# A change to a kernel

A Trainium2 kernel in raw Bass. Each change is traced through the code before it is run; then its result is given, and at the end why.

## The inputs

From the reference program:

~~~python
D_MODEL = 1024
BATCH = 1
SEQ = 512
DEPTH = 2
N_A_LAYERS = DEPTH // 2
N_B_LAYERS = DEPTH - N_A_LAYERS
N_HEADS = 8
A_HEAD_DIM = 64
A_QK_WIDTH = N_HEADS * 2 * A_HEAD_DIM
A_V_WIDTH = N_HEADS * 2 * A_HEAD_DIM
B_GROUPS = ((128, 1), (512, 4), (2048, 16))
B_NUM_GROUPS = len(B_GROUPS)
B_HEAD_DIM = 64
B_QK_WIDTH = B_NUM_GROUPS * N_HEADS * B_HEAD_DIM
B_OUT_WIDTH = N_HEADS * B_HEAD_DIM
Q_BLOCK = 128
REL_BUCKETS = 32
REL_MAX_EXACT = 16
REL_MAX_DIST = 2048
MOE_GROUPS = 4
MOE_EXPERTS_PER_GROUP = 8
MOE_EXPERTS = MOE_GROUPS * MOE_EXPERTS_PER_GROUP
MOE_TOP_K = 2
MOE_HIDDEN = 512
MOE_BLOCK = 128
EPS = 1e-6
kernel_name = 'hybrid_yoco_diffattn_dilated_hmoe'
_drawn_inputs = setup_inputs
def setup_inputs(seed: int = 0) -> dict:
    key = jax.random.key(seed)
    ks = jax.random.split(key, 28)
    D = D_MODEL
    def nrm(k, shape, scale):
        return jax.random.normal(k, shape, jnp.float32) * scale
    def gain(k, shape):
        return 1.0 + 0.02 * jax.random.normal(k, shape, jnp.float32)
    return {
        'x': nrm(ks[0], (BATCH, SEQ, D), 1.0),
        'c': nrm(ks[1], (BATCH, D), 1.0),
        'rel_bias': nrm(ks[2], (REL_BUCKETS, N_HEADS), 0.5),
        'ada_w': nrm(ks[3], (DEPTH, D, 6 * D), 0.02),
        'ada_b': nrm(ks[4], (DEPTH, 6 * D), 0.02),
        'norm_attn': gain(ks[5], (DEPTH, D)),
        'norm_ffn': gain(ks[6], (DEPTH, D)),
        'a_w_qkv': nrm(ks[7], (N_A_LAYERS, D, 2 * A_QK_WIDTH + A_V_WIDTH), D ** -0.5),
        'a_q_norm': gain(ks[8], (N_A_LAYERS, A_HEAD_DIM)),
        'a_k_norm': gain(ks[9], (N_A_LAYERS, A_HEAD_DIM)),
        'a_lambda': nrm(ks[10], (N_A_LAYERS, 4, A_HEAD_DIM), 0.1),
        'a_subln': gain(ks[11], (N_A_LAYERS, 2 * A_HEAD_DIM)),
        'a_w_o': nrm(ks[12], (N_A_LAYERS, A_V_WIDTH, D), A_V_WIDTH ** -0.5),
        'kv_norm': gain(ks[13], (D,)),
        'kv_ada_w': nrm(ks[14], (D, 2 * D), 0.02),
        'kv_ada_b': nrm(ks[15], (2 * D,), 0.02),
        'kv_w': nrm(ks[16], (D, 2 * B_QK_WIDTH), D ** -0.5),
        'kv_k_norm': gain(ks[17], (B_NUM_GROUPS, B_HEAD_DIM)),
        'b_w_q': nrm(ks[18], (N_B_LAYERS, D, B_QK_WIDTH), D ** -0.5),
        'b_q_norm': gain(ks[19], (N_B_LAYERS, B_NUM_GROUPS, B_HEAD_DIM)),
        'b_w_o': nrm(ks[20], (N_B_LAYERS, B_OUT_WIDTH, D), B_OUT_WIDTH ** -0.5),
        'moe_w_group': nrm(ks[21], (DEPTH, D, MOE_GROUPS), D ** -0.5),
        'moe_b_group': nrm(ks[22], (DEPTH, MOE_GROUPS), 0.01),
        'moe_w_expert': nrm(ks[23], (DEPTH, D, MOE_EXPERTS), D ** -0.5),
        'moe_b_expert': nrm(ks[24], (DEPTH, MOE_EXPERTS), 0.01),
        'moe_w_gate': nrm(ks[25], (DEPTH, MOE_EXPERTS, D, MOE_HIDDEN), D ** -0.5),
        'moe_w_up': nrm(ks[26], (DEPTH, MOE_EXPERTS, D, MOE_HIDDEN), D ** -0.5),
        'moe_w_down': nrm(ks[27], (DEPTH, MOE_EXPERTS, MOE_HIDDEN, D), MOE_HIDDEN ** -0.5),
    }
def setup_inputs(seed=0):
    import zlib
    import numpy as np
    out = dict(_drawn_inputs(seed))
    spreads = {}
    factors = {'norm_attn': 7.802,
     'a_q_norm': 8.0,
     'a_k_norm': 6.35,
     'a_subln': 3.907,
     'kv_norm': 8.0,
     'kv_ada_b': 6.49,
     'kv_k_norm': 8.0,
     'b_q_norm': 8.0,
     'moe_b_group': 3.868,
     'moe_b_expert': 5.536}
    for name, (base, spread) in spreads.items():
        noise = np.random.default_rng([zlib.crc32(name.encode()), seed]).standard_normal(out[name].shape)
        drawn = base * np.exp(spread * noise) if base else spread * noise
        out[name] = jnp.asarray(drawn.astype(out[name].dtype))
    for name, factor in factors.items():
        out[name] = (out[name] * factor).astype(out[name].dtype)
    return out
~~~

## The kernel

This version passes the check below. Parts that the changes do not touch are left out, as marked.

~~~python
import math
from contextlib import ExitStack
import numpy as np
import concourse.bass as bass
from concourse import mybir
F32 = mybir.dt.float32
I32 = mybir.dt.int32
ALU = mybir.AluOpType
ACT = mybir.ActivationFunctionType
AX = mybir.AxisListType
ds = bass.ds
P = 128
D = 1024
S = 512
LAYERS = 2
KC = D // P
TC = S // P
H = 8
DH = 64
GROUPS = 3
BUCKETS, MAX_EXACT, MAX_DIST = 32, 16, 2048
NG, PER_G, E, HID = 4, 8, 32, 512
# ... lines 23 to 27 left out
HALF = 512
# ... lines 29 to 31 left out
C_ID, C_TRI, C_ONE = 0, 128, 256
# ... lines 33 to 91 left out
def block_order():
    mods = [("mod", 0, i) for i in range(N_MOD0)]
    order = mods[0:4] + [("kq", 0, 0), ("v", 0, 0)] + mods[4:7] + [("kq", 0, 1)] + mods[7:12] + [("v", 0, 1), ("kq", 0, 2)]
    order += mods[12:15] + [("kq", 0, 3)] + mods[15:17] + [("wo", 0, 0)] + mods[17:19] + [("wo", 0, 1)] + mods[19:]
# ... lines 96 to 149 left out
        self.eng, self.sem, self.base, self.n, self.it, self.per = eng, sem, 0, 0, 0, 0
# ... lines 151 to 161 left out
        self.sem, self.base = sem, base
    def __call__(self, value):
        return self.sem, value + self.base
def program(nc, t, const, masks, buckets, out):
    with ExitStack() as ctx:
# ... lines 167 to 173 left out
        X = sb("X", [P, TC * D])
        XN = sb("XN", [P, TC * D])
        HT = sb("HT", [P, KC * S])
        T = sb("T", [P, H * S])
        V = sb("V", [P, TC * GROUPS * HALF])
        W = sb("W", [P, 3840])
        C = sb("C", [P, C_END])
# ... lines 181 to 201 left out
        bank = [psum[:, 512 * i:512 * (i + 1)] for i in range(8)]
        tok_ov, dst_ov = (XN[:, OV_ROUNDS * E * i:OV_ROUNDS * E * (i + 1)].bitcast(I32) for i in range(2))
        gate_ov = XN[:, 2 * OV_ROUNDS * E:3 * OV_ROUNDS * E]
        ident, flip = C[:, C_ID:C_ID + P], V[:, 5376:5376 + P]
        tri, ones = C[:, C_TRI:C_TRI + P], C[:, C_ONE:C_ONE + P]
        x3 = X[:, :].rearrange("p (c n) -> p c n", c=TC)
        xn3 = XN[:, :].rearrange("p (c n) -> p c n", c=TC)
        ht3 = HT[:, :].rearrange("p (k s) -> p k s", k=KC)
        rw3 = rw[:, :].rearrange("p (k n) -> p k n", k=KC)
        vw = [D, GROUPS * HALF]
        val = [V[:, 0:TC * w].rearrange("p (c n) -> p c n", c=TC) for w in vw]
        T3 = T[:, :].rearrange("p (h s) -> p h s", h=H)
        mods, kvm = (modall[:, 0:48], modall[:, 64:112]), modall[:, 48:64]
        fb_d = dram("bias_scratch", [H, FALL])
        xn_d = [dram(f"xn_scratch{l}", [S, D]) for l in range(LAYERS)]
        ys_d = [dram(f"expert_rows{l}", [2 * S, D]) for l in range(LAYERS)]
        w_in = [sem(f"w_in{i}") for i in range(RING)]
        mod_pe, mod_part, mod_sum, half_sum = sem("mod_pe"), sem("mod_part"), sem("mod_sum"), sem("half_sum")
        mod_red, mod_col, half_red, half_col = sem("mod_red"), sem("mod_col"), sem("half_red"), sem("half_col")
        mod_ready = sem("mod_ready")
        const_in, x_in, vec_in, bias_in, col_in = sem("const_in"), sem("x_in"), sem("vec_in"), sem("bias_in"), sem("col_in")
        setup_pe, setup_dve, setup_act = sem("setup_pe"), sem("setup_dve"), sem("setup_act")
        fb_out, hank_in = sem("fb_out"), sem("hank_in")
        dve_s, act_s, pool_s = sem("dve_step"), sem("act_step"), sem("pool_step")
        out_done, rw_clear = sem("out_done"), sem("rw_clear")
        counts = dict(
            ss_ready=TC, rms_arg=TC, rms_root=TC, xn_ready=TC, xt_pe=KC, ht_ready=KC,
            proj_pe=UNITS0, proj_free=UNITS0, sq_ready=16, ms_pe=16, q_root=16, qk_pe=0, qk_t=0,
            s_pe=STEPS0, logits=STEPS0, exps=STEPS0, probs=STEPS0, pt_pe=STEPS0, pt=STEPS0,
            o_pe=STEPS0, o_out=STEPS0, sub_arg=4, sub_root=4, sub_ready=4, ot_pe=H, ot_ready=H,
            wo_pe=2 * TC, y_added=2 * TC, x_re_in=16, diag=2, gate_pe=2, gate_row=4,
            ss2=TC, arg2=TC, root2=TC, xn2=TC, xt2_pe=KC, ht2=KC // 2 + 1, ht2_v=KC // 2 + 2, xn_out=16,
            rw_in=96, route_pe=2, route_e=2, route_e_done=2, picked=3, rank_pe=3, ranks_read=1,
            tab_f=1, tab_pe=1, tok_ready=1, eid_ready=1, flag_ready=1, g_zero=1,
            xr_pe=2 * NB, xr_t=2 * NB - 1, gu_pe=2 * NB, silu=NB, hid=NB, hid_pe=NB, hid_t=NB, dn_pe=2 * NB,
            y_evac=2 * NB, scat_all=1, x_new=TC)
        turns = dict(gath=[16 * ((NB + 1) // 2), 16 * (NB // 2)], scat=[16 * ((NB + 1) // 2), 16 * (NB // 2)])
        sems = {n: sem(n) for n in counts}
        sems2 = {n: [sem(f"{n}{i}") for i in range(2)] for n in turns}
        rows_in = [sem(f"rows_in{c}") for c in range(TC)]
        t1_in, t1_pe, t1_copy = sem("t1_in"), sem("t1_pe"), sem("t1_copy")
        HTQ, HTP = (ring[:, i, :].rearrange("p (k s) -> p k s", k=KC) for i in (3, 4))
        work = ring[:, 4:6, :].rearrange("p a n -> p (a n)")
        N_TILES, N_STEPS = 24, 16
        SQ = [W[:, 2048 + S * i:2048 + S * (i + 1)] for i in range(2)]
        RS = W[:, 3072:3072 + S]
        PT = [[W[:, 1024 * i + S * hd:1024 * i + S * (hd + 1)] for hd in range(2)] for i in range(2)]
        PB = [work[:, 6144 + 1024 * i:6144 + 1024 * (i + 1)].rearrange("p (h c n) -> p h c n", h=2, c=2) for i in range(2)]
        NM, SM = (W[:, 3584 + 64 * i:3648 + 64 * i].rearrange("p (q h) -> p q h", h=H) for i in range(2))
        OU = XN[:, :].rearrange("p (k t n) -> p k t n", k=2, t=4)
        q_ht, htp = sem("q_ht"), sem("htp")
        P0 = [W[:, 1536 * j:1536 * j + 1024].rearrange("p (i n) -> p i n", i=2) for j in range(2)]
        PT0, SQ0, RS0 = W[:, 1024:1536], W[:, 1536:2048], W[:, 2048:2560]
        ACC = [W[:, 2560 + HALF * i:2560 + HALF * (i + 1)] for i in range(2)]
        OT0 = [V[:, 4096 + S * h:4096 + S * (h + 1)] for h in range(4)] + [HT[:, S * h:S * (h + 1)] for h in range(4)]
# ... lines 257 to 263 stand in the diff
        def tile0(h, kind):
            at = 512 * ((2 * h + kind) % 8)
            return X[:, at:at + 512]
        stat_pe, w_arg, w_exp, share, share_pe, o_t = (sem("stat_pe"), sem("w_arg"), sem("w_exp"), sem("share"),
                                                       sem("share_pe"), sem("o_t"))
        def kq_tile(n):
            at = 512 * (n % 12)
            return work[:, at:at + 512]
        def by_residue(a):
            return a.rearrange("p (r n) -> p n r", r=4)
        def in_order(a):
            return a.rearrange("p (n r) -> p r n", r=4)
        def residues(a):
            return a.rearrange("p (r n) -> p r n", r=4)
        sm = [dict(**{n: Signal(sems[n], l * k) for n, k in counts.items()},
                              **{n: [Signal(x, l * k[i]) for i, x in enumerate(sems2[n])] for n, k in turns.items()})
              for l in range(LAYERS)]
        ov_from_one = ["dn_pe", "xr_pe", "xr_t"]
        ov_names = ["w", "g", "xr_pe", "xr_t", "gu_pe", "silu", "hid", "hid_pe", "hid_t", "dn_pe", "y", "scat", "step",
                    "tab_f", "tab_pe", "tok", "step_dve", "step_tab"]
        ov = [dict(**{n: Signal(sem(f"ov_{n}_{l}"), int(n in ov_from_one)) for n in ov_names})
              for l in range(LAYERS)]
        LT = W[:, 2048:2560]
        def turn_bank(k):
            return bank[2 + k % 6]
        def slot(n):
            return ring[:, SLOT[n], :]
        half_in = [sem(f"half_in{i}") for i in range(2)]
        def half_slot(i):
            return ring[:, 5, 2048 * (i % 2):2048 * (i % 2 + 1)].rearrange("p (k n) -> p k n", k=KC)
        def slot3(n, k=KC):
            return slot(n).rearrange("p (k m) -> p k m", k=k)
        def arrived(eng, n):
            eng.wait_ge(w_in[SLOT[n]], ARRIVED[n])
        def by_pairs(a):
            return a.rearrange("(a p j) -> p a j", p=P, j=2)
        def expert_weights(l, e):
            g = t["moe_w_gate"][l, ds(e, 1)].rearrange("o (a p j) n -> p (o a) (j n)", p=P, j=2)
            u = t["moe_w_up"][l, ds(e, 1)].rearrange("o (a p j) n -> p (o a) (j n)", p=P, j=2)
            d = t["moe_w_down"][l, ds(e, 1)].rearrange("o (k p) n -> p (o k) n", p=P)
            return g, u, d
# ... lines 305 to 307 left out
        def _(sp):
# ... lines 309 to 337 left out
            def rows_back(l):
                sp.wait_ge(*sm[l]["scat_all"](1))
                for c in range(TC):
                    if c >= 3:
                        sp.wait_ge(*sm[l]["x_new"](c - 2))
                    at = V[:, (c % 3) * 2 * D:(c % 3 + 1) * 2 * D].rearrange("p (k n) -> p k n", k=2)
                    sp.dma_start(at, ys_d[l].rearrange("(k c p) n -> c p k n", k=2, p=P)[c]).then_inc(rows_in[c], 16)
            for l in range(LAYERS):
                for n, (kind, layer, i) in enumerate(ORDER):
# ... lines 347 to 355 left out
                    elif kind == "kq":
                        slot_free(n)
                        if l == 0:
                            parts = [(t["a_w_qkv"][0], D + 2 * P * i), (t["a_w_qkv"][0], 2 * P * i)]
# ... lines 360 to 399 left out
                            g, u, d = expert_weights(l, e)
                            sp.wait_ge(*ov[l]["dn_pe"](e + u0))
                            sp.dma_start(slot3(0, 4), g).then_inc(ov[l]["w"].sem, 16)
                            sp.dma_start(slot3(1, 4), u).then_inc(ov[l]["w"].sem, 16)
                            sp.dma_start(slot3(2, 4), d).then_inc(ov[l]["w"].sem, 16)
                    sp.wait_ge(*ov[l]["dn_pe"](OV_ROUNDS * E))
            rows_back(1)
            for c in range(TC):
                sp.wait_ge(*sm[1]["x_new"](c + 1))
                sp.dma_start(out[0, c * P:(c + 1) * P, :], x3[:, c, :]).then_inc(out_done, 16)
            sp.wait_ge(out_done, 16 * TC)
        @block.gpsimd
        def _(pool):
            step = Steps(pool, pool_s)
            pool.memset(rw3[:, :, NR:64], 0.0).then_inc(rw_clear, 1)
            pool.dma_start(x3, t["x"][0].rearrange("(c p) n -> p c n", p=P)).then_inc(x_in, 16)
            for o in ov:
                for sig in (o["dn_pe"], o["xr_pe"], o["xr_t"]):
                    pool.sem_inc(sig.sem, 1)
            pool.wait_ge(setup_dve, 6)
            pool.dma_start(fb_d, W[0:H, 0:FALL]).then_inc(fb_out, 16)
            pool.wait_ge(fb_out, 16)
            hankel = bass.AP(fb_d.tensor, 0, [[1, P], [FALL, H], [1, S]])
            pool.dma_start(V[:, 0:H * S].rearrange("p (h s) -> p h s", h=H), hankel).then_inc(hank_in, 16)
            for l in range(LAYERS):
                s, o = sm[l], ov[l]
                def gate_diag(to, cols):
                    pool.tensor_tensor(to, ident.unsqueeze(1).broadcast_to([P, KC, P]),
                                       cols.unsqueeze(2).broadcast_to([P, KC, P]), ALU.mult).then_inc(s["diag"].sem, 1)
                if l == 0:
                    pool.wait_ge(*s["s_pe"](STEPS0))
                    pool.dma_start(x3, t["x"][0].rearrange("(c p) n -> p c n", p=P)).then_inc(s["x_re_in"].sem, 16)
                    pool.wait_ge(mod_col, N_MOD0)
                    pool.wait_ge(*s["logits"](STEPS0))
                    pool.wait_ge(*s["proj_free"](UNITS0))
                else:
                    pool.wait_ge(*s["logits"](N_STEPS))
                gate_diag(ga_diag[l], mods[l][:, 16:24])
                for j in range(2):
                    pool.dma_start(rw3[:, j::2, 0:NG], t["moe_w_group"][l].rearrange("(a p j) n -> j p a n", p=P, j=2)[j]).then_inc(s["rw_in"].sem, 16)
                for j in range(2):
# ... lines 441 to 453 stand in the diff
                    hankel4 = bass.AP(fb_d.tensor, FDIST, [[1, P], [FALL, H], [1, P]])
                    pool.dma_start(XN[:, 1024:1024 + H * P].rearrange("p (h s) -> p h s", h=H), hankel4).then_inc(t1_in, 16)
                pool.wait_ge(*s["g_zero"](1))
                last_token, last_row = pool.to_reg(S - 1), pool.to_reg(2 * S - 1)
                def gather(rows, b, signal):
                    pool.indirect_dma_start(V[:, b * D:(b + 1) * D], None, xn_d[l],
                                            bass.IndirectOffsetOnAxis(ap=rows, axis=0),
                                            bounds_check=last_token, oob_is_err=False).then_inc(signal, 16)
                def scatter(rows, b, signal):
                    pool.indirect_dma_start(ys_d[l], bass.IndirectOffsetOnAxis(ap=rows, axis=0),
                                            HT[:, b * D:(b + 1) * D], None,
                                            bounds_check=last_row, oob_is_err=False).then_inc(signal, 16)
                def column(p):
                    return slice(COLS[p], COLS[p] + 1)
                pool.wait_ge(*s["tok_ready"](1))
                for p in range(2):
                    gather(tok[:, column(p)], p, s["gath"][p].sem)
                pool.wait_ge(*s["flag_ready"](1))
                for p in range(NB):
                    b = p % 2
                    if p + 2 < NB:
                        pool.wait_ge(*s["xr_pe"](p * 2 + 2))
                        gather(tok[:, column(p + 2)], b, s["gath"][b].sem)
                    pool.wait_ge(*s["y_evac"](p * 2 + 2))
                    scatter(dst[:, column(p)], b, s["scat"][b].sem)
                for b in range(2):
                    pool.wait_ge(*s["scat"][b](turns["scat"][b]))
                most = pool.value_load(flag[0:1, 0:1], min_val=0, max_val=S)
                with pool.If(most > 0):
                    main_step, step = step, Steps(pool, o["step"].sem)
                    pool.wait_ge(*o["tok"](OV_ROUNDS))
                    for b in range(OV_ROUNDS):
                        with pool.Fori(0, E) as e:
                            step.enter(e, 3)
                            u0 = b * E
                            pool.wait_ge(*o["xr_pe"](e * 2 + 2 * u0))
                            step(pool.tensor_copy(tokc[:, 0:1], tok_ov[:, ds(e + b * E, 1)]))
                            pool.tensor_tensor(pause[:, :], C[:, 0:1], C[:, 1:2], ALU.add)
                            step(pool.tensor_copy(gatec[:, :], gate_ov[:, ds(e + b * E, 1)]))
                            pool.tensor_tensor(pause[:, :], C[:, 0:1], C[:, 1:2], ALU.add)
                            gather(tokc[:, 0:1], 0, o["g"].sem)
# ... lines 495 to 503 left out
        def _(act):
# ... lines 505 to 520 left out
            for l in range(LAYERS):
                for i, src in enumerate((t["ada_b"][l, 3 * D:4 * D], t["ada_b"][l, 4 * D:5 * D], t["norm_ffn"][l])):
# ... lines 523 to 525 left out
            act.dma_start(V[0:BUCKETS + 1, 4096:4096 + FALL], buckets).then_inc(bias_in, 16)
            act.dma_start(V[0:BUCKETS, 4096 + FALL:4096 + FALL + H], t["rel_bias"]).then_inc(bias_in, 16)
# ... lines 528 to 531 left out
            for l in range(LAYERS):
                s, o = sm[l], ov[l]
                mod, scl = mods[l], scls[:, l]
# ... lines 535 to 544 left out
                for c in range(TC):
# ... lines 546 to 551 left out
                    junk = HT[:, 0:D] if l == 0 else W[:, 2048:2048 + D]
# ... lines 553 to 556 left out
                if l == 0:
# ... lines 558 to 611 left out
                    for n in range(UNITS0 + 6):
# ... lines 613 to 636 left out
                        if n == 28:
                            act.wait_ge(*s["gate_pe"](1))
# ... lines 639 to 643 left out
                else:
# ... lines 645 to 705 left out
                    act.activation(HT[0:H, 2048:3072], HT[0:H, 2048:3072], ACT.Exp).then_inc(w_exp, 1)
                if l == 1:
                    act.wait_ge(*s["gate_pe"](1))
# ... lines 709 to 711 left out
                def square(c):
                    act.wait_ge(*s["y_added"](TC + c + 1))
                    if c:
                        act.wait_ge(*s["ss2"](c))
                    act.activation(W[:, 1024:1024 + D], x3[:, c, :], ACT.Square,
# ... lines 717 to 731 left out
                act.wait_ge(*s["route_pe"](1))
# ... lines 733 to 737 left out
                act.wait_ge(*s["gate_pe"](2))
                for i in range(2):
                    act.activation(gf_row[:, HALF * i:HALF * (i + 1)], bank[5 + i], ACT.Identity).then_inc(s["gate_row"].sem, 1)
# ... lines 741 to 745 left out
                def rows_t(e, b):
                    for r in range(2 if e else 1):
# ... lines 748 to 750 left out
                        for q in range(4):
                            k = 4 * r + q
                            ins = act.activation(V[:, 2 * D + b * D + k * P:2 * D + b * D + (k + 1) * P],
# ... lines 754 to 756 left out
                def silu(e, b):
# ... lines 758 to 760 left out
                    act.activation(V[:, 4 * D + b * HALF:4 * D + (b + 1) * HALF], bank[2 + b][:, :],
# ... lines 762 to 772 left out
                with act.If(most > 0):
                    for bb in range(OV_ROUNDS):
                        with act.Fori(0, E) as e:
                            u0 = bb * E
                            for r in range(2):
                                act.wait_ge(*o["xr_pe"](e * 2 + (2 * u0 + r + 1)))
                                for q in range(4):
                                    k = 4 * r + q
                                    ins = act.activation(V[:, 2 * D + k * P:2 * D + (k + 1) * P],
# ... lines 782 to 785 left out
                            act.activation(V[:, 4 * D:4 * D + HALF], bank[2][:, :], ACT.Silu).then_inc(o["silu"].sem, 1)
        @block.vector
        def _(dve):
# ... lines 789 to 809 left out
            dve.memset(V[BUCKETS:BUCKETS + 1, 4096 + FALL:4096 + FALL + H], NEG).then_inc(setup_dve, 1)
# ... lines 811 to 813 left out
            for l in range(LAYERS):
                s, o = sm[l], ov[l]
                mod, scl = mods[l], scls[:, l]
                def mean_square(sq, arg, c):
                    dve.wait_ge(*sq(c + 1))
                    dve.tensor_scalar(small[:, 4 + c:5 + c], small[:, c:c + 1], 1.0 / D, EPS, ALU.mult, ALU.add).then_inc(arg.sem, 1)
# ... lines 820 to 861 left out
                if l == 0:
# ... lines 863 to 929 left out
                    for n in range(UNITS0 + 6):
# ... lines 931 to 947 left out
                        if n == 25:
                            dve.wait_ge(mod_col, N_MOD0)
                            scales(scl, 1, mod[:, 32:40], colF[:, 2 * KC:3 * KC])
                            for which, at, gain in ((2, kvm[:, 8:16], V_KN), (0, mods[1][:, 8:16], V_NA + KC)):
                                ins = scales(scls[:, 1], which, at, colV[:, gain:gain + KC])
                            ins.then_inc(mod_ready, 1)
                else:
# ... lines 955 to 1014 left out
                    e0, e1, za, zb = (HT[0:H, 2048 + S * i:2048 + S * (i + 1)].rearrange("p (n r) -> p n r", r=4)
# ... lines 1016 to 1040 left out
                for u in range(2 * TC):
                    hf, c = divmod(u, TC)
                    cols = slice(hf * HALF, (hf + 1) * HALF)
                    dve.wait_ge(*s["wo_pe"](u + 1))
                    step(dve.tensor_tensor(W[:, 0:HALF], bank[WO_BANKS[l][u]], ga_row[l][:, cols], ALU.mult))
                    dve.tensor_tensor(x3[:, c, cols], x3[:, c, cols], W[:, 0:HALF], ALU.add).then_inc(s["y_added"].sem, 1)
                    dve.wait_ge(*s["y_added"](u + 1))
                    if u == 5:
                        mean_square(s["ss2"], s["arg2"], 0)
                    if u == 6:
                        normalised(s["root2"], s["xn2"], 0, pairs=True)
                        for ch in (1, 2):
                            mean_square(s["ss2"], s["arg2"], ch)
                        for ch in (1, 2):
                            normalised(s["root2"], s["xn2"], ch, pairs=True)
                mean_square(s["ss2"], s["arg2"], 3)
                normalised(s["root2"], s["xn2"], 3, pairs=True)
                for k in range(1, KC, 2):
                    dve.wait_ge(*s["xt2_pe"](k + 1))
                    if k == 1:
                        dve.wait_ge(*s["wo_pe"](2 * TC))
                    dve.tensor_scalar(ht3[:, k, :], turn_bank(k), scl[:, 1, k:k + 1], mod[:, 24 + k:25 + k],
                                      ALU.mult, ALU.add).then_inc(s["ht2_v"].sem, 1)
                dve.wait_ge(*s["route_pe"](1))
                dve.tensor_copy(LT[64:P, :], bank[0][64:P, :]).then_inc(s["ht2_v"].sem, 1)
                dve.wait_ge(*s["route_pe"](2))
                dve.wait_ge(*s["rw_in"](96))
                A = 2 * TC
                LG = W[:, 0:TC * NR].rearrange("p (c n) -> p c n", c=TC)
                gl, el = LG[:, :, 0:NG], LG[:, :, NG:NR]
                EQ = W[:, 144:272].rearrange("p (c n) -> p c n", c=TC)
                EQG = W[:, 144:160].rearrange("p (c n) -> p c n", c=TC)
                OH = [W[:, 3072 + 128 * i:3200 + 128 * i].rearrange("p (c n) -> p c n", c=TC) for i in range(2)]
                OHS = W[:, 3072:3328].rearrange("p (a n) -> p a n", n=E)
                OHW = W[:, 0:2 * A * E].rearrange("p (a n) -> p a n", n=2 * E)
                EM = W[:, 528:656].rearrange("p (c n) -> p c n", c=TC)
                M3 = W[:, 656:784].rearrange("p (c n) -> p c n", c=TC)
                ranks = bank[1][:, 0:TC * E].rearrange("p (c n) -> p c n", c=TC)
                R2, OV = W[:, 3328:3456], W[:, 3456:3584]
                key, rank, base, extra = (W[:, 3584 + 32 * i:3616 + 32 * i] for i in range(4))
                at_slot, n_ge, at_row, over_by = (W[:, 3712 + 8 * i:3720 + 8 * i] for i in range(4))
                ov_row = W[:, 3744:3744 + A * OV_ROUNDS]
# ... lines 1083 to 1091 stand in the diff
                e21 = small2[:, 36:40]
                gsum, gw, den, p1 = small[:, 4:8], small[:, 8:12], small[:, 12:16], small[:, 16:20]
                pen = small[:, 20:36]
                pen3 = pen.rearrange("p (c n) -> p c n", c=TC)
                def over(a, n):
                    return a.unsqueeze(2).broadcast_to([P, TC, n])
                def per_chunk(a, n):
                    return a.unsqueeze(1).broadcast_to([P, TC, n])
                step(dve.tensor_tensor(LG, bank[1][:, 0:TC * NR].rearrange("p (c n) -> p c n", c=TC),
                                       per_chunk(rbias[:, :], NR), ALU.add))
                iog, ioe = per_chunk(C[:, C_IG:C_IG + NG], NG), per_chunk(C[:, C_IE:C_IE + E], E)
                step(dve.tensor_reduce(gmax, gl, AX.X, ALU.max))
                step(dve.tensor_tensor(EQG, gl, over(gmax, NG), ALU.is_equal))
                step(dve.tensor_tensor(EQG, EQG, iog, ALU.mult))
                step(dve.tensor_reduce(gidx, EQG, AX.X, ALU.min))
                step(dve.tensor_tensor(pen3, iog, over(gidx, NG), ALU.is_equal))
                dve.tensor_tensor(eg, gl, over(gmax, NG), ALU.subtract).then_inc(s["route_e"].sem, 1)
                step(dve.tensor_scalar(pen, pen, -NEG, NEG, ALU.mult, ALU.add))
                step(dve.tensor_tensor(EM.rearrange("p c (g n) -> p c g n", g=NG),
                                       el.rearrange("p c (g n) -> p c g n", g=NG),
                                       pen3.unsqueeze(3).broadcast_to([P, TC, NG, PER_G]), ALU.add))
                for i, (m, ix) in enumerate(((m1, i1), (m2, i2))):
                    step(dve.tensor_reduce(m, EM, AX.X, ALU.max))
                    step(dve.tensor_tensor(EQ, EM, over(m, E), ALU.is_equal))
                    step(dve.tensor_tensor(EQ, EQ, ioe, ALU.mult))
                    step(dve.tensor_reduce(ix, EQ, AX.X, ALU.min))
                    step(dve.tensor_tensor(OH[i], ioe, over(ix, E), ALU.is_equal))
                    if i == 0:
                        step(dve.scalar_tensor_tensor(EM, OH[0], 2 * NEG, EM, ALU.mult, ALU.add))
                dve.tensor_tensor(M3, OH[0], OH[1], ALU.add).then_inc(s["picked"].sem, 1)
                dve.tensor_tensor(e21, m2, m1, ALU.subtract).then_inc(s["route_e"].sem, 1)
                dve.wait_ge(*s["route_e_done"](1))
                step(dve.tensor_reduce(gsum, eg, AX.X, ALU.add))
                step(dve.reciprocal(gw, gsum))
                dve.wait_ge(*s["route_e_done"](2))
                step(dve.tensor_scalar(den, e21, 1.0, None, ALU.add))
                step(dve.reciprocal(p1, den))
                step(dve.tensor_tensor(gates[:, 0, :], p1, gw, ALU.mult))
                step(dve.tensor_tensor(gates[:, 1, :], gates[:, 0, :], e21, ALU.mult))
                def weigh(a, n):
                    return dve.tensor_tensor(a[:, :, n:2 * n], a[:, :, 0:n],
# ... lines 1133 to 1137 left out
                dve.wait_ge(*s["rank_pe"](1))
                total = bank[1][:, 4 * E:5 * E]
                dve.scalar_tensor_tensor(key, total, float(E), C[:, C_KEY:C_KEY + E], ALU.mult, ALU.add)
                step(dve.tensor_scalar(key_col, bank[1][0:E, 5 * E:5 * E + 1], float(E), C[0:E, C_KCOL:C_KCOL + 1], ALU.mult, ALU.add))
                dve.tensor_scalar(above, key[0:E, :], key_col, None, ALU.is_lt).then_inc(s["picked"].sem, 1)
                num = C[0:E, C_NUM:C_NUM + E]
                step(dve.tensor_scalar(below, key[0:E, :], key_col, None, ALU.is_gt))
                step(dve.tensor_reduce(rank_col, below, AX.X, ALU.add))
                dve.tensor_scalar(below, num, rank_col, C[0:E, C_NCOL:C_NCOL + 1], ALU.is_equal, ALU.mult).then_inc(s["picked"].sem, 1)
                dve.wait_ge(*s["rank_pe"](2))
# ... lines 1148 to 1158 left out
                dve.wait_ge(*s["rank_pe"](3))
# ... lines 1160 to 1173 left out
                step(dve.tensor_tensor(over_total, total, extra, ALU.subtract))
                dve.tensor_reduce(pen[:, 0:1], over_total, AX.X, ALU.max).then_inc(s["ranks_read"].sem, 1)
# ... lines 1176 to 1187 left out
                if l == 0:
# ... lines 1189 to 1191 left out
                    dve.tensor_tensor(T3[:, :, P:2 * P], T3[:, :, 0:P], every_head(XN[:, P:2 * P]), ALU.add)
                    dve.tensor_tensor(T3[:, :, 2 * P:3 * P], T3[:, :, 2 * P:3 * P], every_head(XN[:, 0:P]), ALU.add)
                dve.wait_ge(*s["xr_pe"](2))
                for q in range(4):
                    k = 4 + q
                    ins = dve.tensor_scalar(V[:, 2 * D + k * P:2 * D + (k + 1) * P], bank[1][:, q * P:(q + 1) * P],
                                            scl[:, 1, k:k + 1], mod[:, 24 + k:25 + k], ALU.mult, ALU.add)
                ins.then_inc(s["ht2_v"].sem, 1)
                def hidden(e, b):
                    dve.wait_ge(*s["silu"](e + 1))
                    dve.wait_ge(*s["gu_pe"](e * 2 + 2))
                    at = V[:, 4 * D + b * HALF:4 * D + (b + 1) * HALF]
                    dve.tensor_tensor(at, at, bank[4 + b][:, :], ALU.mult).then_inc(s["hid"].sem, 1)
                def hidden_t(e, b):
# ... lines 1206 to 1208 left out
                    dve.tensor_copy(V[:, 5 * D + b * HALF:5 * D + (b + 1) * HALF], bank[1][:, :]).then_inc(s["hid_t"].sem, 1)
                def y_out(p, b):
# ... lines 1211 to 1214 left out
                    for hf in range(2):
                        dve.wait_ge(*s["dn_pe"](p * 2 + hf + 1))
                        to = slice(b * D + hf * HALF, b * D + (hf + 1) * HALF)
                        dve.scalar_tensor_tensor(HT[:, to], bank[6 + hf], slot_gate[:, COLS[p]:COLS[p] + 1],
                                                 gf_row[:, hf * HALF:(hf + 1) * HALF], ALU.mult, ALU.mult).then_inc(s["y_evac"].sem, 1)
# ... lines 1220 to 1226 left out
                with dve.If(most > 0):
# ... lines 1228 to 1249 left out
                    for bb in range(OV_ROUNDS):
                        with dve.Fori(0, E) as e:
# ... lines 1252 to 1254 left out
                            at = V[:, 4 * D:4 * D + HALF]
                            dve.tensor_tensor(at, at, bank[4][:, :], ALU.mult).then_inc(o["hid"].sem, 1)
                            dve.wait_ge(*o["hid_pe"](e + (u0 + 1)))
                            dve.tensor_copy(V[:, 5 * D:5 * D + HALF], bank[1][:, :]).then_inc(o["hid_t"].sem, 1)
                            dve.wait_ge(*o["dn_pe"](e + (u0 + 1)))
                            for hf in range(2):
                                dve.scalar_tensor_tensor(HT[:, hf * HALF:(hf + 1) * HALF], bank[6 + hf], gatec[:, 0:1],
                                                         gf_row[:, hf * HALF:(hf + 1) * HALF], ALU.mult, ALU.mult).then_inc(o["y"].sem, 1)
                for c in range(TC):
                    dve.wait_ge(rows_in[c], 16 * (l + 1))
                    r0 = V[:, (c % 3) * 2 * D:(c % 3) * 2 * D + D]
                    r1 = V[:, (c % 3) * 2 * D + D:(c % 3 + 1) * 2 * D]
# ... lines 1267 to 1280 left out
        def _(pe):
# ... lines 1282 to 1286 left out
            rel = V[0:BUCKETS + 1, 4096 + FALL:4096 + FALL + H]
            pe.matmul(bank[2][0:H, :], rel, V[0:BUCKETS + 1, 4096:4096 + 512], start=True, stop=True)
            pe.matmul(bank[3][0:H, 0:3 * P], rel, V[0:BUCKETS + 1, 4608:4608 + 3 * P], start=True, stop=True).then_inc(setup_pe, 1)
            def mod_reduce(i):
# ... lines 1291 to 1296 left out
                for j in range(4):
                    by_two = slice(2 * P * (j // 2) + j % 2, 2 * P * (j // 2 + 1), 2)
                    ins = pe.matmul(bank[6][:, 4 * i + j:4 * i + j + 1], acc[:, by_two if 6 <= i < 10 else slice(j * P, (j + 1) * P)],
                                    C[:, C_32:C_32 + 1] if i < 4 else ones[:, 0:1], start=True, stop=True)
# ... lines 1301 to 1315 left out
            for l in range(LAYERS):
                s, o = sm[l], ov[l]
                if l == 0:
# ... lines 1319 to 1402 left out
                    for n in range(UNITS0 + 6):
# ... lines 1404 to 1407 left out
                        if n == 1:
                            pe.wait_ge(hank_in, 16)
                            for h in range(H):
                                if h >= 2:
                                    pe.wait_ge(setup_act, 1 + h)
                                pe.matmul(bank[(5, 7)[h % 2]], flip, V[:, h * S:(h + 1) * S], start=True,
# ... lines 1414 to 1435 left out
                        elif n == 28:
# ... lines 1437 to 1440 left out
                            for i in range(2):
                                ins = pe.matmul(bank[3 + i], ones, ga_diag[0][:, 4 * i:4 * i + 4, :], start=True, stop=True)
                            ins.then_inc(s["gate_pe"].sem, 1)
# ... lines 1444 to 1457 left out
                    for u in (6, 7):
                        pe.wait_ge(*s["y_added"](u - 5))
                        out_part(u, range(0, 8))
                else:
# ... lines 1462 to 1469 left out
                    def half_reduce(u):
# ... lines 1471 to 1474 left out
                        for i in HALVES_AT[u]:
                            at = 4 * N_MOD0 + 2 * i
                            pe.wait_ge(half_sum, i + 1)
                            for j in range(2):
                                ins = pe.matmul(bank[6][:, at + j:at + j + 1], HALF_ACC[i % 4][:, slice(j, 2 * P, 2) if 4 <= i < 12 else slice(j * P, (j + 1) * P)],
                                                ones[:, 0:1], start=True, stop=True)
# ... lines 1481 to 1598 left out
                    for i in range(2):
                        ins = pe.matmul(bank[6 + i], ones, ga_diag[1][:, 4 * i:4 * i + 4, :], start=True, stop=True)
                    ins.then_inc(s["gate_pe"].sem, 1)
# ... lines 1602 to 1604 left out
                    for hp in range(4):
                        if hp >= 2:
                            pe.wait_ge(o_t, hp - 1)
                        for i in range(2):
                            ins = pe.matmul(bank[(4, 0)[hp % 2] + i], W[0:H, 2560 + hp * P:2560 + (hp + 1) * P],
                                            HT[0:H, 2048 + S * i:2048 + S * (i + 1)], start=True, stop=True)
# ... lines 1611 to 1614 left out
                    for u in range(2 * TC):
                        hf, c = divmod(u, TC)
                        if u >= 4:
                            pe.wait_ge(*s["y_added"]((1, 2, 5, 6)[u - 4]))
                        for k in range(4):
                            ins = pe.matmul(bank[WO_BANKS[1][u]], ht3[:, k, c * P:(c + 1) * P], w3[:, k, hf * HALF:(hf + 1) * HALF],
                                            start=(k == 0), stop=(k == 3))
                        ins.then_inc(s["wo_pe"].sem, 1)
                def stay_warm(n):
                    for _ in range(n):
                        pe.matmul(bank[7], ones, C[:, 0:512], start=True, stop=True)
                pe.wait_ge(*s["y_added"](6))
                pe.wait_ge(*s["xn2"](3))
                for k in range(6):
                    for c in range(3):
                        pe.transpose(turn_bank(k)[:, c * P:(c + 1) * P], xn3[:, c, k * P:(k + 1) * P], ident)
                pe.wait_ge(*s["xn2"](TC))
                for k in range(KC):
                    if k == 6:
                        pe.wait_ge(*s["ht2"](1))
                    if k == 7:
                        pe.wait_ge(*s["ht2_v"](1))
                    for c in (range(3, 4) if k < 6 else range(TC)):
                        ins = pe.transpose(turn_bank(k)[:, c * P:(c + 1) * P], xn3[:, c, k * P:(k + 1) * P], ident)
                    ins.then_inc(s["xt2_pe"].sem, 1)
                pe.wait_ge(*s["rw_in"](96))
                pe.wait_ge(rw_clear, 1)
                pe.wait_ge(*s["y_added"](2 * TC))
                for j in range(KC // 2):
                    pe.wait_ge(*s["ht2"](j + 1))
                    pe.wait_ge(*s["ht2_v"](j + 1))
                    for i in range(2):
                        ins = pe.matmul(bank[0][64 * i:64 * (i + 1), :], rw3[:, 2 * j + i, :], ht3[:, 2 * j + i, :],
                                        start=(j == 0), stop=(j == KC // 2 - 1))
                ins.then_inc(s["route_pe"].sem, 1)
                pe.wait_ge(*s["ht2"](KC // 2 + 1))
                pe.wait_ge(*s["ht2_v"](KC // 2 + 1))
                for c in range(TC):
                    ins = pe.matmul(bank[1][:, c * NR:(c + 1) * NR], LT[:, c * P:(c + 1) * P], C[:, C_SEL:C_SEL + NR],
                                    start=True, stop=True)
                ins.then_inc(s["route_pe"].sem, 1)
# ... lines 1656 to 1662 stand in the diff
                for c in range(TC):
                    if c == 1:
                        pe.matmul(bank[1][:, E:TC * E], tri, m3[:, 1:TC, :], start=False, stop=False)
                    pe.matmul(bank[1][:, (c + 1) * E:(TC + 1) * E], ones, m3[:, c, :].unsqueeze(1).broadcast_to([P, TC - c, E]),
                              start=(c == 0), stop=(c == TC - 1))
                pe.matmul(bank[1][:, 0:E], tri, m3[:, 0, :], start=True, stop=True)
                for c in range(TC):
# ... lines 1670 to 1678 stand in the diff
                        ins = pe.matmul(bank[3 + i], XN[:, 2 * P:3 * P], XN[:, 1024 + S * i:1024 + S * (i + 1)],
                                        start=True, stop=True)
                    ins.then_inc(t1_pe, 1)
                stay_warm(3 if l == 0 else 5)
                ob = W[:, 432:432 + 4 * TC * NB].rearrange("p (a n) -> p a n", n=2 * NB)
                pe.wait_ge(*s["tab_f"](1))
                for a in range(2 * TC):
                    ins = pe.matmul(bank[2][:, 0:2 * NB], W[:, 2048 + a * P:2048 + (a + 1) * P], ob[:, a, :],
                                    start=(a == 0), stop=(a == 2 * TC - 1))
                ins.then_inc(s["tab_pe"].sem, 1)
                stay_warm(5)
                pe.wait_ge(*s["tok_ready"](1))
                pe.wait_ge(*s["ranks_read"](1))
                if l == 0:
                    pe.wait_ge(t1_copy, 2)
                m = AT["moe", l, 0]
                def rows(p, r):
                    b = p % 2
                    if r == 0:
                        pe.wait_ge(*s["gath"][b](16 * (p // 2 + 1)))
                    if p:
                        pe.wait_ge(*s["xr_t"](p * 2 + r - 1))
                    to = bank[1] if (p, r) == (0, 1) else bank[0]
                    for q in range(4):
                        k = 4 * r + q
                        ins = pe.transpose(to[:, q * P:(q + 1) * P], V[:, b * D + k * P:b * D + (k + 1) * P], ident)
                    ins.then_inc(s["xr_pe"].sem, 1)
                def gate_up(p, between=None):
                    b, n = p % 2, halves(p)
                    w = P // n
                    pe.wait_ge(*s["xr_t"](p * 2 + 1))
                    if p >= 2:
                        pe.wait_ge(*s["hid"](p - 1))
                    for i, kind in enumerate("gu"):
                        if i and p == 0:
                            rows(1, 0)
                        elif i:
                            hidden_t(between)
                        at = [m + MOE_AT[p, kind, half] for half in range(n)]
                        for x in at:
                            arrived(pe, x)
                        for k in range(KC):
                            if p == 0 and i == 0 and k == 4:
                                pe.wait_ge(*s["ht2_v"](KC // 2 + 2))
                            for half, x in enumerate(at):
                                col = 2 * D + b * D + k * P + half * w
                                ins = pe.matmul(bank[2 + 2 * i + b][half * w:(half + 1) * w, :], V[:, col:col + w],
                                                slot3(x)[:, k, :], start=(k == 0), stop=(k == KC - 1))
                        ins.then_inc(s["gu_pe"].sem, 1)
                def hidden_t(p):
# ... lines 1729 to 1732 left out
                    for k in range(4):
                        at = 4 * D + b * HALF + k * P
                        ins = pe.transpose(bank[1][:, k * P:(k + 1) * P], V[:, at:at + P], ident)
                    ins.then_inc(s["hid_pe"].sem, 1)
                def down(p):
# ... lines 1738 to 1747 left out
                    for hf in range(2):
                        if hf and p + 2 < NB:
                            rows(p + 2, 1)
                        for k in range(4):
                            for half, x in enumerate(at):
                                col = 5 * D + b * HALF + k * P + half * w
                                ins = pe.matmul(bank[6 + hf][half * w:(half + 1) * w, :], V[:, col:col + w],
# ... lines 1755 to 1768 left out
                with pe.If(most > 0):
# ... lines 1770 to 1780 left out
                    for bb in range(OV_ROUNDS):
                        with pe.Fori(0, E) as e:
                            u0 = bb * E
                            pe.wait_ge(*o["g"](e * 16 + (16 * u0 + 16)))
                            for r in range(2):
                                pe.wait_ge(*o["xr_t"](e * 2 + (2 * u0 + r)))
                                for q in range(4):
                                    k = 4 * r + q
                                    ins = pe.transpose(bank[0][:, q * P:(q + 1) * P], V[:, k * P:(k + 1) * P], ident)
# ... lines 1790 to 1792 left out
                            for i in range(2):
                                for k in range(KC):
                                    ins = pe.matmul(bank[2 + 2 * i][:, :], V[:, 2 * D + k * P:2 * D + (k + 1) * P],
# ... lines 1796 to 1798 left out
                            for k in range(4):
                                ins = pe.transpose(bank[1][:, k * P:(k + 1) * P],
                                                   V[:, 4 * D + k * P:4 * D + (k + 1) * P], ident)
                            ins.then_inc(o["hid_pe"].sem, 1)
                            pe.wait_ge(*o["hid_t"](e + (u0 + 1)))
                            for hf in range(2):
                                for k in range(4):
                                    ins = pe.matmul(bank[6 + hf][:, :], V[:, 5 * D + k * P:5 * D + (k + 1) * P],
# ... lines 1807 to 1816 left out
def kernel(**inputs):
# ... lines 1818 to 1828 left out
    out = nc.dram_tensor("out_0_dram", (1, S, D), F32, kind="ExternalOutput").ap()
# ... lines 1830 to 1832 left out
~~~

## The check

Each version is built for the chip and then run in the instruction-level simulator with its race detector on. The run must end, and the outputs must be finite and agree with the reference within bounds. A version can fail by a data race, a semaphore race, a deadlock, NaN or inf, wrong values, a read of memory that it has not written, or a refusal by the build. The simulator fills memory that was never written with NaN and refuses most reads of bytes that still belong to an earlier tile.

## Change 1, to the kernel above

~~~diff
--- before.py
+++ after.py
@@ -257,7 +257,7 @@
         JUNK0 = W[:, 3584:3712]
         S0, SSQ = (W[:, 3712 + 32 * i:3744 + 32 * i].rearrange("p (c h) -> p c h", c=TC) for i in range(2))
         ga_diag, ga_row = (T3[:, :, 0:P], T[:, 0:D].rearrange("p (k n) -> p k n", k=KC)), (W[:, 2560:3584], T[:, D:2 * D])
-        gf_diag, gf_row = HT[:, 2048:3072].rearrange("p (k n) -> p k n", k=KC), XN[:, 2048:3072]
+        gf_row = W[:, 1024:2048]
         HALF_ACC = [W[:, 2048 + 256 * i:2304 + 256 * i] for i in range(4)]
         def probs0(x):
             return P0[x % 2 if x > STEP_AT[TAIL - 1] else 0]
@@ -441,13 +441,13 @@
                     pool.dma_start(rw3[:, j::2, NG:NR], t["moe_w_expert"][l].rearrange("(a p j) n -> j p a n", p=P, j=2)[j]).then_inc(s["rw_in"].sem, 16)
                 pool.dma_start(rbias[:, 0:NG], t["moe_b_group"][l:l + 1, :].broadcast_to([P, NG])).then_inc(s["rw_in"].sem, 16)
                 pool.dma_start(rbias[:, NG:NR], t["moe_b_expert"][l:l + 1, :].broadcast_to([P, E])).then_inc(s["rw_in"].sem, 16)
+                pool.wait_ge(*s["gate_pe"](1))
+                gate_diag(ga_diag[l], mods[l][:, 40:48])
+                pool.wait_ge(*s["y_added"](1))
+                pool.memset(V[:, 0:2 * D], 0.0).then_inc(s["g_zero"].sem, 1)
                 pool.wait_ge(*s["xn2"](TC))
                 pool.dma_start(xn_d[l].rearrange("(c p) n -> p c n", p=P), xn3).then_inc(s["xn_out"].sem, 16)
-                pool.wait_ge(*s["y_added"](2 * TC))
-                pool.memset(V[:, 0:2 * D], 0.0).then_inc(s["g_zero"].sem, 1)
                 pool.wait_ge(*s["xn_out"](16))
-                pool.wait_ge(*s["route_pe"](1))
-                gate_diag(gf_diag, mods[l][:, 40:48])
                 if l == 0:
                     pool.wait_ge(*s["xt2_pe"](KC))
                     pool.dma_start(XN[:, 0:3 * P], masks).then_inc(t1_in, 16)
@@ -1083,9 +1083,9 @@
                 PR = W[:, 0:A * E].rearrange("p (a n) -> p a n", n=E)
                 GE = W[:, 256:256 + A * (NB + 1)].rearrange("p (a n) -> p a n", n=NB + 1)
                 OB = W[:, 432:432 + 2 * A * NB].rearrange("p (a n) -> p a n", n=2 * NB)
-                over_total = W[:, 1024:1024 + E]
-                above, below = W[0:E, 1056:1056 + E], W[0:E, 1088:1088 + E]
-                key_col, rank_col = W[0:E, 1120:1121], W[0:E, 1121:1122]
+                over_total = W[:, 784:784 + E]
+                above, below = W[0:E, 816:816 + E], W[0:E, 848:848 + E]
+                key_col, rank_col = W[0:E, 880:881], W[0:E, 881:882]
                 gmax, gidx, m1, i1, m2, i2 = (small2[:, 0:4], small2[:, 4:8], small2[:, 8:12], small2[:, 12:16],
                                               small2[:, 16:20], small[:, 0:4])
                 eg = small2[:, 20:36].rearrange("p (c n) -> p c n", c=TC)
@@ -1656,7 +1656,7 @@
                 stay_warm(4)
                 pe.wait_ge(*s["diag"](2))
                 for i in range(2):
-                    ins = pe.matmul(bank[5 + i], ones, gf_diag[:, 4 * i:4 * i + 4, :], start=True, stop=True)
+                    ins = pe.matmul(bank[5 + i], ones, ga_diag[l][:, 4 * i:4 * i + 4, :], start=True, stop=True)
                 ins.then_inc(s["gate_pe"].sem, 1)
                 pe.wait_ge(*s["picked"](1))
                 m3 = W[:, 656:784].rearrange("p (c n) -> p c n", c=TC)
@@ -1670,9 +1670,9 @@
                     ins = pe.matmul(bank[1][0:E, 5 * E:5 * E + 1], m3[:, c, :], ones[:, 0:1], start=(c == 0), stop=(c == TC - 1))
                 ins.then_inc(s["rank_pe"].sem, 1)
                 pe.wait_ge(*s["picked"](2))
-                pe.matmul(bank[2][:, 64:64 + E], ones[0:E, :], W[0:E, 1056:1056 + E], start=True, stop=True).then_inc(s["rank_pe"].sem, 1)
+                pe.matmul(bank[2][:, 64:64 + E], ones[0:E, :], W[0:E, 816:816 + E], start=True, stop=True).then_inc(s["rank_pe"].sem, 1)
                 pe.wait_ge(*s["picked"](3))
-                pe.matmul(bank[0][:, 0:E], ones[0:E, :], W[0:E, 1088:1088 + E], start=True, stop=True).then_inc(s["rank_pe"].sem, 1)
+                pe.matmul(bank[0][:, 0:E], ones[0:E, :], W[0:E, 848:848 + E], start=True, stop=True).then_inc(s["rank_pe"].sem, 1)
                 if l == 0:
                     pe.wait_ge(t1_in, 32)
                     for i in range(2):
~~~

### Trace

1. The diff, hunk by hunk.
   - Names: `gf_diag` (HT 2048:3072) goes. `gf_row` moves from XN 2048:3072 to `W[:, 1024:2048]`.
   - Pool: the second `gate_diag` now writes `ga_diag[l]` after `gate_pe(1)`. The `g_zero` memset of `V[:, 0:2 * D]` waits `y_added(1)` instead of `y_added(2 * TC)`. Both move ahead of `xn2(TC)`, and the Pool wait on `route_pe(1)` goes.
   - DVE: `over_total`, `above`, `below`, `key_col`, `rank_col` move from W 1024:1122 to W 784:882.
   - PE: the second gate matmul reads `ga_diag[l]`. Two rank matmuls read W 816:848 and 848:880.

2. Does the second diagonal overwrite the first while PE reads it? PE signals `gate_pe` on the last of two `ga_diag` matmuls. The Trainium skill (TensorE page) states that matmuls start and complete in program order, so value 1 covers both reads. Pool waits `gate_pe(1)` before the second write, and `diag` goes from 1 to 2 only afterwards. PE waits `diag(2)` before reading again. Layer 1 bases are added by `Signal`: `diag` 2, `gate_pe` 2, so the waits become 3 and 4. The handoff is closed.

3. Who else touches those T bytes? In layer 0 `ga_diag[0]` is T3 columns 0:128 of each head. `s_pe(STEPS0)` and `logits(STEPS0)` stand before the first diagonal, so attention has ended its use of T. Later T3 0:P must hold the new bias, made from `bank[3 + i]` after `t1_pe`. PE issues those matmuls after the second gate matmuls, so a copy that follows `t1_pe` comes after the read of the diagonal. The copying line is left out, but its source does not exist before `t1_pe`. In layer 1 the diagonal is T 0:1024 and `ga_row[1]` is T 1024:2048. They are disjoint, so `y_added` reads are untouched.

4. Are `mods[l][:, 40:48]` ready earlier? Layer 0: Pool waits `mod_col, N_MOD0` before the first diagonal, covering columns 40:48. Layer 1: these columns come from halves. With `at = 4 * N_MOD0 + 2 * i` and the paired range `4 <= i < 12` matching columns 24:40 of `mods[1]`, the base is 80 and N_MOD0 is 20. Columns 40:48 are modall 104:112, halves 12 to 15, the last ones. The old `route_pe(1)` wait was far later, so this is the serious question.

5. The halves land in `bank[6][:, at + j]`, columns 80:112. `half_reduce` is defined in the layer 1 attention branch, and the following gate matmuls write `bank[6 + i]` over its 512 columns. A correct run needs every half column taken out of bank 6 before that write, otherwise the version that passes would already have a write against an unordered read. The evacuation and the PE wait are in left-out lines. The reuse of bank 6 implies that the extraction precedes `gate_pe(1)`, and the Pool wait inherits that order. Had the halves been reduced after the gate, they would also have landed on the gate output; no printed line does so. This closes, with the residual that extraction and the final column write might be separate instructions.

6. Does the early memset clear live V data? Layer 0 values are V 0:4096; head outputs are `OT0` at V 4096:6144 and HT. `y_added(1)` follows `wo_pe(1)`, a full accumulation over all eight heads for unit 0. All transposed head outputs, and hence all value matmuls on PE, precede it. Units 6 and 7 still read V from 4096 up, outside 0:2048. Layer 1 values span V 0:6144, but `wo_pe(1)` needs `ht3[:, 0..3]`, built from the finished head outputs; the remaining units read HT and weights. The printed DVE work between units touches W, X and XN. Layer 0's row DMAs into V were read before `x_new`. No printed access to V 0:2048 falls between the old and new position.

7. Does V 0:2048 still get its zeros before the gathers? Pool waits `g_zero(1)` and `tok_ready(1)` before `gather(...)`, so the memset is complete when a row is fetched. Zeros beneath skipped indices remain.

8. Which protection leaves with `y_added(2 * TC)` and `route_pe(1)`? The store of `xn3` waits `xn2(TC)`. Masks and the hankel block enter XN after `xn_out(16)` and `xt2_pe(KC)`, so store and transposes are finished. `route_pe(1)` protected HT 2048:3072, now not written by Pool. Scatter reads HT after `y_evac`. Nothing else printed rested on them.

9. Is there a cycle? Pool issues the six router loads (6 x 16 = 96) before the new waits. `gate_pe(1)` needs `diag(1)`, already issued; `y_added(1)` needs PE, ACT and DVE only. Nothing before it waits for `g_zero`, `xn_out` or `diag(2)`. No cycle.

10. Is W 1024:2048 free for `gf_row`? ACT's `square(c)` writes exactly these columns, c = 0 to 3. `ss2` reaches 4, DVE issues the last `arg2`, and the normalised rows, transposes, routing and `gate_pe(2)` follow. The row write is therefore later than all four squares. Routing tables: OHW 0:512, EM 528:656, M3 656:784, table operands 2048:3072, OH 3072:3328, R2 and OV to 3584. The old rank scratch at 1024:1122 would collide, but it has moved too.

11. Does rank scratch at 784:882 meet anything? M3 ends at 784 exclusive. GE begins at 256 with 8 * (NB + 1) columns and OB at 432; keeping these apart needs NB + 1 <= 22, so NB <= 21. OB then ends at most at 432 + 336 = 768. `above` is 816:848 and PE reads 816:848; `below` is 848:880 and PE reads 848:880; columns 880 and 881 hold the scalars. All agree, with start partition 0 and 32 partitions.

12. Lifetime of `gf_row`: DVE reads it in every `y_out` and in the overflow loop. Layer 1 attention reuses W 1024:2048 through PT, after `x_new` on the same DVE stream. The left-out overflow setup could use W, which cannot be decided here. In exchange, no ACT write to XN races the `xn3` store any more.

13. Weighing: the riskiest new access is Pool's read of `mods[1][:, 40:48]` after `gate_pe(1)`, closed by the gate matmul's reuse of `bank[6 + i]`. Next is the early memset, closed by `wo_pe(1)` being a full sum. No fault follows from the printed lines, so the forecast is a pass with some doubt over unseen scratch in W and the half evacuation.

Verdict before the run: it passes the check (chance of passing: 82 in 100).

### Result

The version passed the check. It also gave the right result on a Trainium2 chip.

## Why change 1 passed

A near version failed with a data race:

~~~text
RaceCondition: Single-core race (core 0)
WRITE(W) without proper synchronization with prior op READ(W) which is PE instruction #758, but this WRITE is only synchronized with PE instructions through #748.
Prior Instruction I-7745 :  PE Matmult out=[dt.float32@psum_set+1024:[[4096, 128], [1, 40]]] in=[dt.float32@W_set+592:[[3840, 128], [1, 40]], dt.float32@W_set+2560:[[3840, 128], [1, 128]]] start_tensor_calc=False stop_tensor_calc=False tile_size=(128, 128) tile_position=(0, 0) 
[cut]
~~~

From that version to this one:

~~~diff
--- before.py
+++ after.py
@@ -1084,7 +1084,7 @@
                 GE = W[:, 256:256 + A * (NB + 1)].rearrange("p (a n) -> p a n", n=NB + 1)
                 OB = W[:, 432:432 + 2 * A * NB].rearrange("p (a n) -> p a n", n=2 * NB)
-                over_total = W[:, 2560:2560 + E]
-                above, below = W[0:E, 2592:2592 + E], W[0:E, 2624:2624 + E]
-                key_col, rank_col = W[0:E, 2656:2657], W[0:E, 2657:2658]
+                over_total = W[:, 784:784 + E]
+                above, below = W[0:E, 816:816 + E], W[0:E, 848:848 + E]
+                key_col, rank_col = W[0:E, 880:881], W[0:E, 881:882]
                 gmax, gidx, m1, i1, m2, i2 = (small2[:, 0:4], small2[:, 4:8], small2[:, 8:12], small2[:, 12:16],
                                               small2[:, 16:20], small[:, 0:4])
@@ -1671,7 +1671,7 @@
                 ins.then_inc(s["rank_pe"].sem, 1)
                 pe.wait_ge(*s["picked"](2))
-                pe.matmul(bank[2][:, 64:64 + E], ones[0:E, :], W[0:E, 2592:2592 + E], start=True, stop=True).then_inc(s["rank_pe"].sem, 1)
+                pe.matmul(bank[2][:, 64:64 + E], ones[0:E, :], W[0:E, 816:816 + E], start=True, stop=True).then_inc(s["rank_pe"].sem, 1)
                 pe.wait_ge(*s["picked"](3))
-                pe.matmul(bank[0][:, 0:E], ones[0:E, :], W[0:E, 2624:2624 + E], start=True, stop=True).then_inc(s["rank_pe"].sem, 1)
+                pe.matmul(bank[0][:, 0:E], ones[0:E, :], W[0:E, 848:848 + E], start=True, stop=True).then_inc(s["rank_pe"].sem, 1)
                 if l == 0:
                     pe.wait_ge(t1_in, 32)
~~~

The easiest place to break is the rank scratch, which must leave W 1024:1122 because `gf_row = W[:, 1024:2048]` now lives there. `over_total = W[:, 784:784 + E]` keeps it right. `over_total` is written after `rank_pe(3)`, while PE may already be in the table matmuls that read `W[:, 2048 + a * P:2048 + (a + 1) * P]` and `ob[:, a, :]`.

The near version used `W[:, 2560:2560 + E]`. The message's read has operands at W+2560 and at W+592, the latter 40 columns wide. So `2 * NB` is 40, and 432 + 4 * 40 = 592 and 2048 + 4 * 128 = 2560 give a = 4. From the `rank_pe(3)` matmul, two bias matmuls plus `stay_warm(3)` in layer 0, or `stay_warm(5)` in layer 1, make five instructions. The a = 4 matmul is then the tenth, which fits #748 to #758. The message does not name the write; it is likely `over_total`, at 2560:2592.

In the passing version the scratch spans 784:882. OB ends at 432 + 8 * 40 = 752, M3 ends at 784 and `gf_row` starts at 1024, so these neither overlap the scratch nor need a new wait. The rule comes from the message and the code: scratch written after `rank_pe(3)` must avoid operands that PE reads later without a wait between them.

The trace in hindsight. The forecast was right. Step 11 decided it, with step 10 giving the table range 2048:3072; its bound of 768 for OB holds, and the message makes the end 752.

Step 9, "needs PE, ACT and DVE only": `y_added(1)` also needs `ga_row`, hence Pool's `diag(1)`, already issued.

Step 12, "races the xn3 store any more": the old write waited `gate_pe(2)`, which needed `diag(2)`, issued after `xn_out(16)`. It was ordered.

Steps 5 and 13 infer the half evacuation from left-out lines. Step 6 takes `wo_pe(1)` for a full sum in layer 0, where unit 0 is not printed. Steps 3 and 12 also touch left-out lines. The pass shows no fault there in the simulator; the chip run gave the right result.

To carry over. When scratch moves within a shared buffer, compare its new range with every operand that the other engine may still read when the scratch is written, including matmuls issued after the last one waited for.
